# A change to a kernel

A Trainium2 kernel in Tile for eight cores. Each change is traced through the code before it is run; then its result is given, and at the end why.

## The inputs

From the reference program:

~~~python
D_MODEL = 1024
BATCH = 1
SEQ = 1024
DEPTH = 1
F32 = jnp.float32
N_META = 16
EPS = 1e-5
ROPE_THETA = 500000.0
ATT_HEADS = 8
ATT_KV_HEADS = 2
ATT_HEAD_DIM = 64
ATT_WIDTH = ATT_HEADS * ATT_HEAD_DIM
IDX_HEADS = 8
IDX_DIM = 32
IDX_SCALE = (IDX_DIM ** -0.5) * (IDX_HEADS ** -0.5)
TOPK_MAX = 256
Q_BLOCK = 128
HG_HEADS = 4
HG_DK = 128
HG_DV = 128
HG_KWIDTH = HG_HEADS * HG_DK
HG_WIDTH = HG_HEADS * HG_DV
HG_CHUNK = 64
N_EXPERTS = 32
TOP_K = 4
D_FF = 1024
SWIGLU_LIMIT = 7.0
SWIGLU_ALPHA = 1.702
MOE_BLOCK = 128
IN_SPLITS = (ATT_WIDTH, ATT_KV_HEADS * ATT_HEAD_DIM, ATT_KV_HEADS * ATT_HEAD_DIM,
             IDX_HEADS * IDX_DIM, IDX_DIM, IDX_HEADS,
             HG_KWIDTH, HG_KWIDTH, HG_WIDTH, HG_WIDTH, D_MODEL, D_MODEL)
IN_COLS = sum(IN_SPLITS)
kernel_name = "hybrid_dsa_hgrn2_moe_meta"
_drawn_inputs = setup_float32
def setup_float32(seed: int = 0) -> dict:
    key = jax.random.key(0)
    ks = jax.random.split(key, 20)
    D = D_MODEL
    def nrm(k, shape, scale):
        return jax.random.normal(k, shape, F32) * scale
    return {
        "x": nrm(ks[0], (BATCH, SEQ, D), 1.0),
        "meta_tokens": nrm(ks[1], (N_META, D), 1.0),
        "attn_norm_g": 1.0 + nrm(ks[2], (DEPTH, D), 0.01),
        "w_in": nrm(ks[3], (DEPTH, D, IN_COLS), D ** -0.5),
        "hgrn_norm_g": 1.0 + nrm(ks[4], (DEPTH, HG_WIDTH), 0.01),
        "w_up_attn": nrm(ks[5], (DEPTH, ATT_WIDTH, D), ATT_WIDTH ** -0.5),
        "w_up_hgrn": nrm(ks[6], (DEPTH, HG_WIDTH, D), HG_WIDTH ** -0.5),
        "w_out": nrm(ks[7], (DEPTH, D, D), D ** -0.5),
        "hgrn_lb_logits": nrm(ks[8], (DEPTH + 1, HG_KWIDTH), 0.5),
        "ffn_norm_g": 1.0 + nrm(ks[9], (DEPTH, D), 0.01),
        "router_w": nrm(ks[10], (DEPTH, D, N_EXPERTS), D ** -0.5),
        "router_b": nrm(ks[11], (DEPTH, N_EXPERTS), 0.01),
        "w_gate": nrm(ks[12], (DEPTH, N_EXPERTS, D, D_FF), D ** -0.5),
        "b_gate": nrm(ks[13], (DEPTH, N_EXPERTS, D_FF), 0.01),
        "w_up": nrm(ks[14], (DEPTH, N_EXPERTS, D, D_FF), D ** -0.5),
        "b_up": nrm(ks[15], (DEPTH, N_EXPERTS, D_FF), 0.01),
        "w_down": nrm(ks[16], (DEPTH, N_EXPERTS, D_FF, D), D_FF ** -0.5),
        "b_down": nrm(ks[17], (DEPTH, N_EXPERTS, D), 0.01),
        "final_norm_g": 1.0 + nrm(ks[18], (D,), 0.01),
    }
def setup_float32(seed=0):
    import zlib
    import numpy as np
    out = dict(_drawn_inputs(seed))
    spreads = {}
    factors = {'hgrn_norm_g': 2.882, 'b_gate': 8.0, 'b_up': 8.0, 'b_down': 8.0, 'final_norm_g': 5.808}
    for name, (base, spread) in spreads.items():
        noise = np.random.default_rng([zlib.crc32(name.encode()), seed]).standard_normal(out[name].shape)
        drawn = base * np.exp(spread * noise) if base else spread * noise
        out[name] = __import__('jax').numpy.asarray(drawn.astype(out[name].dtype))
    for name, factor in factors.items():
        out[name] = (out[name] * factor).astype(out[name].dtype)
    return out
def setup_inputs():
    return {k: jnp.asarray(v).astype(jnp.bfloat16) for k, v in setup_float32(0).items()}
~~~

## The kernel

This version passes the check below. Parts that the changes do not touch are left out, as marked.

~~~python
import numpy as np
import concourse.bass as bass
from concourse import mybir
from concourse.kernels.custom_comms import mesh
F32 = mybir.dt.float32
F16 = mybir.dt.float16
BF16 = mybir.dt.bfloat16
U32 = mybir.dt.uint32
U16 = mybir.dt.uint16
AF = mybir.ActivationFunctionType
ALU = mybir.AluOpType
AX = mybir.AxisListType
GROUPS = [list(range(8))]
EIGHT = ("core_a", "core_b", "hbm")
T = 128
NM = 16
NK = 1040
D = 1024
KT = 8
CAP = 192
CH = (128, CAP - 128)
NEG = -60000.0
N_BISECT = 15
N_BIS1 = 13
N_PRE = 3
W_OUT = 3
C_Q, C_K, C_V, C_IQ, C_IK, C_IW = 0, 512, 640, 768, 1024, 1056
C_HQ, C_HF, C_HI, C_HG, C_GA, C_GH = 1064, 1576, 2088, 2600, 3112, 4136
def input_shard_spec():
    return {
        "x": (None, EIGHT, None),
        "w_gate": (None, EIGHT, None, None),
        "w_up": (None, EIGHT, None, None),
        "w_down": (None, EIGHT, None, None),
        "b_gate": (None, EIGHT, None),
        "b_up": (None, EIGHT, None),
        "b_down": (None, EIGHT, None),
    }
DBG = None
def _rope_tables():
    pos = np.arange(1040, dtype=np.float32)
    def tab(d):
        rot = d // 4
        half = rot // 2
        inv = (np.float32(500000.0) ** (-np.arange(half, dtype=np.float32) * np.float32(2.0) / np.float32(rot))).astype(np.float32)
        ang = pos[:, None] * inv[None, :]
        return np.cos(ang).astype(np.float32), np.sin(ang).astype(np.float32)
    c64, s64 = tab(64)
    c32, s32 = tab(32)
    t = np.concatenate([c64, c64, -s64, s64, c32, c32, -s32, s32], axis=1)
    return np.ascontiguousarray(t.astype(np.float32))
def kernel(tc, ins, outs):
    nc = tc.nc
    V, S, G, PE, SY = nc.vector, nc.scalar, nc.gpsimd, nc.tensor, nc.sync
    out = outs[0]
    pid = nc.partition_id()
    def dbg(name, ap, dt=None):
        if DBG is None:
            return
        t = nc.dram_tensor("dbg_" + name, list(ap.shape), ap.dtype)
        SY.dma_start(out=t[tuple(slice(None) for _ in ap.shape)], in_=ap)
        DBG.append("dbg_" + name)
# ... lines 63 to 66 left out
    islot = np.tile(np.arange(256, dtype=np.float16)[None, :], (128, 1))
# ... lines 68 to 70 left out
    bm = (r[:, None] // 16 == np.arange(8)[None, :]).astype(np.float16)
    c16 = nc.inline_tensor(np.ascontiguousarray(np.concatenate([eye, lt, le, ones, islot, erep, bm], axis=1)), name="c16")
    p2 = np.tile((0.5 ** np.arange(1, N_BISECT + 1, dtype=np.float32))[None, :], (128, 1)).astype(np.float32)
    tok1 = (np.arange(8)[None, :] * 128 + r[:, None] + 1).astype(np.float32)
    pad = (1025 + r[:, None] + np.array([[0, 128]])).astype(np.float32)
    c32 = nc.inline_tensor(np.ascontiguousarray(np.concatenate([np.eye(128, dtype=np.float32), tok1, pad, np.tile(np.arange(8, dtype=np.float32)[None, :], (128, 1)), p2], axis=1)), name="c32")
    rope = nc.inline_tensor(_rope_tables(), name="rope_t")
    zall = nc.dram_tensor("zall", [1024, 1024], F16)
    ydr = [nc.dram_tensor("ydr%d" % i, [1024 + 192, 512], BF16) for i in range(2)]
    with tc.sbuf_pool(name="const", bufs=1) as cp, tc.sbuf_pool(name="keep", bufs=1) as kp, \
            tc.sbuf_pool(name="ew", bufs=N_PRE) as ew:
        C16 = cp.tile([128, 512 + 256 + 136], F16, name="C16")
        C32 = cp.tile([128, 146 + N_BISECT], F32, name="C32")
        ident, lt16, le16, ones16 = (C16[:, i * 128:(i + 1) * 128] for i in range(4))
        islot16 = C16[:, 512:768]
        ident32 = C32[:, 0:128]
        tok1c = C32[:, 128:136]
        pad2 = C32[:, 136:138]
        rank8 = C32[:, 138:146]
        pw2 = C32[:, 146:146 + N_BISECT]
# ... lines 91 to 93 left out
        def after(a, b, cls):
            tc.add_manual_dep(a.ins, b.ins.name, mybir.DependencyInfo(cls, mybir.DependencyReason.DATA), reason="order")
        def nosync(a, b):
            after(a, b, mybir.DependencyClass.NoSync)
        def bulk(out, in_, hold=None, w=W_OUT):
            d = SY.dma_start(out=out, in_=in_)
            for dep in ([hist[-w]] if len(hist) >= w else []) + ([hold] if hold is not None else []):
                after(d, dep, mybir.DependencyClass.Sync)
            hist.append(d)
        h = kp.tile([128, 1024], F32, name="h")
        esrc = []
        for e in range(4):
            for nm in ("w_gate", "w_up", "w_down"):
                esrc.append(ins[nm][0, e].rearrange("(k p) f -> p k f", p=128))
        ewt = {}
        def load_expert(i, pool, hold={}, w_out=W_OUT):
            w = ewt.get(i) or pool.tile([128, 8, 1024], BF16, name="wexp")
            for q in range(4):
                bulk(w[:, 2 * q:2 * q + 2, :], esrc[i][:, 2 * q:2 * q + 2, :], hold.get(q), w_out)
            ewt[i] = w
        bT = kp.tile([128, 120], F32, name="bT")
        with tc.sbuf_pool(name="pk", bufs=1) as pk, tc.sbuf_pool(name="wr", bufs=4) as wr, tc.sbuf_pool(name="r4", bufs=3) as r4, \
                tc.sbuf_pool(name="r2", bufs=10) as r2, tc.sbuf_pool(name="rh", bufs=6) as rh, \
                tc.psum_pool(name="ps2p", bufs=3) as ps2p, tc.psum_pool(name="ps1p", bufs=2) as ps1p:
            def ps1(shape, dt=F32):
                return ps1p.tile(shape, dt, name="ps1")
            def ps2():
                return ps2p.tile([128, 1024], F32, name="ps2")
            def f4(shape=(128, NK)):
                return r4.tile(list(shape), F32, name="f4", tag="f4")
            def t2(shape):
                return r2.tile(list(shape), F32, name="t2", tag="t2")
            def h2(shape, dt=F16):
                return rh.tile(list(shape), dt, name="h2", tag="h2")
            order = tc.manual_schedule(engines={mybir.EngineType.PE, mybir.EngineType.Activation, mybir.EngineType.DVE, mybir.EngineType.Pool, mybir.EngineType.SP})
            with order:
                xt = pk.tile([128, 1024], BF16, name="xt")
                mt = h2([16, 1024], BF16)
                qT = pk.tile([128, 4, 2, 128], F16, name="qT")
                iqT = pk.tile([128, 2, 4, 128], F16, name="iqT")
                G.memset(iqT[:], 0.0)
                G.memset(qT[:], 0.0)
                wz = pk.tile([128, 512], F16, name="wz")
                V.memset(wz[:], 0.0)
# ... lines 138 to 140 left out
                grow = pk.tile([8, 128], BF16, name="grow")
                vrow = pk.tile([120, 128], BF16, name="vrow")
                G.memset(vrow[0:8, :], 0.0)
                pidu = pk.tile([128, 1], U32, name="pidu")
                ropet = pk.tile([128, 48], F32, name="ropet")
                ropem = pk.tile([16, 48], F32, name="ropem")
                SY.dma_start(out=xt[:], in_=ins["x"][0])
                SY.dma_start(out=grow[:], in_=ins["attn_norm_g"][0].rearrange("(k p) -> k p", p=128))
                S.dma_start(out=C16[:], in_=c16[:, :])
                S.dma_start(out=mt[:], in_=ins["meta_tokens"][:, :])
                SY.dma_start(out=ropet[:], in_=rope[bass.ds(pid * 128 + 16, 128), :])
                win = ins["w_in"][0].rearrange("(k p) c -> p k c", p=128)
                def load_w(src, n, hold=None):
                    w = wr.tile([128, 8, 552], BF16, name="wa")
                    bulk(w[:, 0:4, 0:n], src[:, 0:4, :], hold)
                    bulk(w[:, 4:8, 0:n], src[:, 4:8, :])
                    return w
# ... lines 158 to 160 left out
                rwt = pk.tile([128, 8, 32], BF16, name="rwt")
                rbb = pk.tile([128, 32], BF16, name="rbb")
                hgb = pk.tile([128, 512], BF16, name="hgb")
                mhalf = cp.tile([128, 1], F32, name="mhalf")
                V.memset(mhalf[:], -0.5)
                pidf = kp.tile([128, 1], F32, name="pidf")
                pid128 = pk.tile([128, 1], F32, name="pid128")
                lbt = pk.tile([128, 4], F32, name="lbt")
                omh = pk.tile([128, 4], F32, name="omh")
                nomh = pk.tile([128, 4], F32, name="nomh")
                lbh = pk.tile([128, 4], F32, name="lbh")
                g2 = bT[:, 8:16]
                def rstd_of(src, n, sq, res, eps_n=1024.0):
                    S.activation(sq, src, AF.Square, accum_out=res)
                    op = V.tensor_scalar(res, res, 1.0 / eps_n, 1e-5, ALU.mult, ALU.add)
                    return G.tensor_tensor(res, res, mhalf[0:n, 0:1].to_broadcast([n, res.shape[1]]), ALU.pow)
                sqj = pk.tile([128, 1024], BF16, name="sqj")
                rs1 = pk.tile([128, 1], F32, name="rs1")
                rs1m = pk.tile([16, 1], F32, name="rs1m")
                xn = h2([128, 1024])
                xnm = h2([16, 1024])
                grf = pk.tile([8, 128], F16, name="grf")
# ... lines 183 to 197 left out
                g1t = pk.tile([128, 8], F32, name="g1t")
                V.tensor_copy(g1t[:], psg[:])
                xnT = pk.tile([128, 8, 144], F16, name="xnT")
# ... lines 201 to 205 left out
                for k in range(5, 8):
                    S.mul(xnT[:, k, 0:128], pt[:, k, :], g1t[:, k:k + 1])
                def proj_tok(ps, w, c0, n, meta=False):
                    cols = slice(128, 144) if meta else slice(0, 128)
                    for k in range(8):
                        PE.matmul(ps, lhsT=xnT[:, k, cols], rhs=w[:, k, c0:c0 + n], start=(k == 0), stop=(k == 7))
# ... lines 212 to 224 left out
                def rope_apply(dst, src, nh, d, tab, n, tg):
# ... lines 226 to 230 left out
                    a = pk.tile([n, nh, 2 * half], F32, name="ra" + tg)
                    b = pk.tile([n, nh, 2 * half], F32, name="rb" + tg)
# ... lines 233 to 237 left out
                kr = pk.tile([128, 2, 64], F16, name="kr")
                ii = pk.tile([128, 9, 32], F16, name="ii")
# ... lines 240 to 243 left out
                krep = pk.tile([128, 3, 128], F16, name="krep")
                V.tensor_copy(krep[:, 0:2, :].rearrange("p g (b d) -> p g b d", b=2), kr[:].unsqueeze(2).to_broadcast([128, 2, 2, 64]))
                V.tensor_copy(krep[:, 2, :].rearrange("p (b d) -> p b d", b=4), ii[:, 8:9, :].to_broadcast([128, 4, 32]))
                ksend = pk.tile([128, 512], F16, name="ksend")
# ... lines 248 to 252 left out
                gath = pk.tile([128, 8, 512], F16, name="gath")
# ... lines 254 to 273 left out
                dg = pk.tile([128, 8, 128], F16, name="dg")
                iw = pk.tile([128, 8], F32, name="iw")
                G.tensor_copy(iw[:], kvi[:, 544:552])
                G.tensor_tensor(dg[:], ident.unsqueeze(1).to_broadcast([128, 8, 128]), kvi[:, 544:552].unsqueeze(2).to_broadcast([128, 8, 128]), ALU.mult)
                scT = pk.tile([128, 4, 128], F16, name="scT")
                G.memset(scT[:], 0.0)
                zt = kp.tile([128, 1024], BF16, name="zt")
# ... lines 281 to 286 left out
                G.memset(one_r[:, :, 128:129], 0.0)
                def proj_feat(ps, w, c0, n):
                    for k in range(8):
                        PE.matmul(ps, lhsT=w[:, k, c0:c0 + 128], rhs=xnT[:, k, 0:n], start=(k == 0), stop=(k == 7))
# ... lines 291 to 293 left out
                kvm = pk.tile([16, 288], F32, name="kvm")
                S.copy(kvm[:], pmv[:])
                krm = pk.tile([16, 2, 64], F16, name="krm")
                rope_apply(krm, kvm[:, 0:128].rearrange("p (h d) -> p h d", d=64), 2, 64, ropem[:], 16, "km")
                ikm = pk.tile([16, 1, 32], F16, name="ikm")
                rope_apply(ikm, kvm[:, 256:288].rearrange("p (h d) -> p h d", d=32), 1, 32, ropem[:], 16, "im")
                krepm = pk.tile([16, 3, 128], F16, name="krepm")
# ... lines 301 to 313 left out
                kTm = pk.tile([128, 3, 16], F16, name="kTm")
                V.tensor_copy(kTm[:], pkm[:])
                vm = pk.tile([16, 128], F16, name="vm")
# ... lines 317 to 322 left out
                vrf = pk.tile([120, 128], F32, name="vrf")
# ... lines 324 to 326 left out
                mk = pk.tile([128, 8], F32, name="mk")
                V.tensor_scalar(mk[:], rank8, pidf[:], None, ALU.is_lt)
                nmk = pk.tile([128, 8], F32, name="nmk")
                V.tensor_scalar(nmk[:], mk[:], -1.0, 1.0, ALU.mult, ALU.add)
                cbias = pk.tile([128, 1024], F16, name="cbias")
                V.tensor_scalar(cbias[:], cb32[:, 0:1024], pid128[:], NEG, ALU.is_gt, ALU.mult)
                segs = ((0, 512), (512, 1024))
                def krhs(which, lo, hi):
                    return gath[:, lo // 128:hi // 128, which * 128:(which + 1) * 128]
                def kout(ps, lo, hi):
                    return ps[:, lo:hi].rearrange("p (a b) -> p a b", b=128)
                psS = ps2()
                mnx = pk.tile([128, 4], F32, name="mnx")
                mn, mx, tm1, tm2 = (mnx[:, i:i + 1] for i in range(4))
                def iqk(hh):
                    ph = ps2()
                    for lo, hi in segs:
                        PE.matmul(kout(ph, lo, hi), lhsT=iqT[:, hh // 4, hh % 4, :], rhs=krhs(2, lo, hi), start=True, stop=True)
                    return ph
# ... lines 346 to 348 left out
                for hh in range(8):
# ... lines 350 to 358 left out
                    if hh == 4:
                        rim = pk.tile([128, 8, 16], F32, name="rim")
                        S.activation(rim[:], pim[:], AF.Relu)
                        G.tensor_tensor(rim[:], rim[:], iw[:].unsqueeze(2).to_broadcast([128, 8, 16]), ALU.mult)
                        scm = pk.tile([128, 16], F32, name="scm")
# ... lines 364 to 369 left out
                    if hh == 5:
                        pvr = ps1([128, 128])
                        PE.matmul(pvr[:], lhsT=erep, rhs=vm[:], start=True, stop=True)
                        vrs = pk.tile([128, 128], F16, name="vrs")
                        S.copy(vrs[:], pvr[:])
                        vmb = pk.tile([128, 8, 64], F16, name="vmb")
# ... lines 376 to 398 left out
                wds = pk.tile([128, N_BISECT], F32, name="wds")
                V.tensor_scalar(wds[:], pw2, mx, None, ALU.mult)
                cand = pk.tile([128, N_BISECT + 1], F32, name="cand")
                cnt = pk.tile([128, N_BISECT], F32, name="cnt")
                stp = pk.tile([128, N_BISECT], F32, name="stp")
                bas = pk.tile([128, N_BISECT], F32, name="bas")
                junk = h2([128, NK], BF16)
                V.tensor_tensor(cand[:, 0:1], mn, wds[:, 0:1], ALU.add)
                def bisect(i):
                    V.tensor_scalar(junk[:], sc[:], cand[:, i:i + 1], None, ALU.is_ge, ALU.add, accum_out=cnt[:, i:i + 1])
                    nxt = min(i + 1, N_BISECT - 1)
                    V.tensor_tensor(bas[:, i:i + 1], cand[:, i:i + 1], wds[:, nxt:nxt + 1], ALU.subtract)
                    V.tensor_scalar(stp[:, i:i + 1], cnt[:, i:i + 1], 255.5, wds[:, i:i + 1], ALU.is_ge, ALU.mult)
                    V.tensor_tensor(cand[:, i + 1:i + 2], bas[:, i:i + 1], stp[:, i:i + 1], ALU.add)
# ... lines 413 to 429 left out
                vh = pk.tile([128, 512], F16, name="vh")
                vhm = pk.tile([16, 512], F16, name="vhm")
# ... lines 432 to 437 left out
                gs = pk.tile([128, 512], F16, name="gs")
                pgs = ps1([128, 512])
                proj_tok(pgs[:], w_hg, 0, 512)
                su = pk.tile([128, 520], U16, name="su")
# ... lines 442 to 455 left out
                gx = pk.tile([128, 512], F16, name="gx")
                S.activation(gx[:], pgs[:], AF.Copy, scale=0.5)
                sga = pk.tile([128, 8, 128], F16, name="sga")
                sgh = pk.tile([128, 8, 128], F16, name="sgh")
                def gate(i):
                    p = ps1([128, 4, 128])
                    for j in range(4):
                        proj_feat(p[:, j, :], w_g[i], j * 128, 128)
                    dst = sga if i >= 2 else sgh
                    q = i % 2
                    S.activation(dst[:, 4 * q:4 * q + 4, :], p[:], AF.Tanh, scale=0.5)
                kes = []
                gate(0)
                for i in range(4):
# ... lines 470 to 474 left out
                    if i == 1:
                        kdT = h2([128, 4, 128])
                        kdTm = pk.tile([16, 4, 128], F16, name="kdTm")
# ... lines 478 to 489 left out
                    if i == 3:
                        sall = pk.tile([128, 8, 520], U16, name="sall")
# ... lines 492 to 497 left out
                Stm = pk.tile([128, 4, 128], F16, name="Stm")
# ... lines 499 to 503 left out
                qe = pk.tile([128, 4, 128], F16, name="qe")
# ... lines 505 to 514 left out
                mb = h2([128, NK])
                V.tensor_scalar(mb[:], sc[:], cand[:, N_BISECT:N_BISECT + 1], -60000.0, ALU.is_lt, ALU.mult)
                dbg("sc", sc[:])
                dbg("mb", mb[:])
                dec = pk.tile([128, 7, 4], F32, name="dec")
# ... lines 520 to 523 left out
                wj = pk.tile([128, 7, 4], F32, name="wj")
# ... lines 525 to 541 left out
                def load_sq(src):
                    w = wr.tile([128, 4096], BF16, name="wa", tag="wa")
                    k = src.shape[1]
                    v = w[:].rearrange("p (k c) -> p k c", k=k)
                    bulk(v[:, 0:k // 2, :], src[:, 0:k // 2, :])
                    bulk(v[:, k // 2:k, :], src[:, k // 2:k, :])
                    return v
# ... lines 549 to 552 left out
                for i in range(3):
                    load_expert(i, ew)
                for yd in ydr:
                    for i in range(5):
                        n = 128 if i < 4 else 96
                        bulk(yd[i * 256:i * 256 + 2 * n, :].rearrange("(p a) c -> p (a c)", p=n), zt[0:n, :])
                g2b = pk.tile([128, 1024], BF16, name="g2b")
                bulk(g2b[:], ins["ffn_norm_g"][:, :].to_broadcast([128, 1024]))
                fgb = kp.tile([128, 1024], BF16, name="fgb")
                bulk(fgb[:], ins["final_norm_g"][:].unsqueeze(0).to_broadcast([128, 1024]))
                pwm4 = ps2()
                for i in range(6):
                    PE.matmul(pwm4[:, 0:512], lhsT=wz[:, 0:128], rhs=wz[:], start=True, stop=True)
# ... lines 566 to 569 left out
                lmm = pk.tile([128, 8, 16], F32, name="lmm")
                V.tensor_tensor(lmm[:], pml, mb[:, 1024:NK].unsqueeze(1).to_broadcast([128, 8, 16]), ALU.add)
                mm = pk.tile([128, 8], F32, name="mm")
                V.tensor_reduce(mm[:], lmm[:], AX.X, ALU.max)
                PE.matmul(pov[:, 0:512], lhsT=wz[:, 0:128], rhs=vmb[:].rearrange("p h d -> p (h d)"), start=True, stop=False, skip_group_check=True)
                nh = pk.tile([128, 8], F32, name="nh")
                hm = pk.tile([128, 8], F32, name="hm")
                sm = pk.tile([128, 8], F32, name="sm")
                def qk(hh):
                    ph = ps2()
                    for lo, hi in segs:
                        PE.matmul(kout(ph, lo, hi), lhsT=qT[:, hh // 2, hh % 2, :], rhs=krhs(hh // 4, lo, hi), start=True, stop=True)
                    return ph
# ... lines 583 to 585 left out
                def p_transpose(hh):
                    pp = pps_[hh] = ps1([128, 8, 128], F16)
                    for i in range(8):
                        PE.transpose(pp[:, i, :], Ps[hh][:, i * 128:(i + 1) * 128], ident)
                def p_copy(hh):
                    pT = pTs[hh] = h2([128, 8, 128])
                    if hh % 2:
                        S.copy(pT[:], pps_[hh][:])
                    else:
                        V.tensor_copy(pT[:], pps_[hh][:])
                def p_v(hh):
                    g = hh // 4
                    for i in range(8):
                        PE.matmul(pov[:, 64 * hh:64 * hh + 64], lhsT=pTs[hh][:, i, :], rhs=gath[:, i, 384 + 64 * g:384 + 64 * g + 64], start=False, stop=False, skip_group_check=True)
# ... lines 600 to 602 left out
                S16 = pk.tile([128, 4, 128], F16, name="S16")
                hr = pk.tile([128, 4], F32, name="hr")
# ... lines 605 to 607 left out
                def mix_h(q):
                    for j in range(4):
                        dt = q * 4 + j
                        for k in range(4):
                            PE.matmul(aux4[:, j, :], lhsT=wuh[:, k, dt * 128:(dt + 1) * 128], rhs=hgT[:, k, :], start=(k == 0), stop=(k == 3))
                def mix_e(q):
                    mv = mixa[:, q]
                    V.scalar_tensor_tensor(mv, sgh[:, 4 * q:4 * q + 4, :], 1.0, aux4, ALU.add, ALU.mult)
                def extra(hh):
                    if hh == 1:
                        PE.matmul(aux, lhsT=ident, rhs=Stm[:], start=True, stop=False)
                        for j in range(7):
                            PE.matmul(aux, lhsT=ident, rhs=sall[:, j, 0:512].bitcast(F16).rearrange("p (h e) -> p h e", h=4), start=False, stop=(j == 6))
# ... lines 621 to 641 left out
                for hh in range(8):
# ... lines 643 to 645 left out
                    P_ = Ps[hh] = h2([128, 1024])
# ... lines 647 to 656 left out
                nh8 = pk.tile([128, 8], F32, name="nh8")
                V.tensor_scalar(nh8[:], nh[:], 8.0, None, ALU.mult)
                V.tensor_tensor(lmm[:], lmm[:], nh8[:].unsqueeze(2).to_broadcast([128, 8, 16]), ALU.add)
                Pm = pk.tile([128, 8, 16], F16, name="Pm")
                S.activation(Pm[:], lmm[:], AF.Exp, scale=0.125)
                p_transpose(7)
                p_copy(6)
# ... lines 664 to 667 left out
                for i in range(4):
                    PE.transpose(aux16[:, i, :], hgr[:, i, :], ident)
                S.copy(hgT, aux16)
                pmT = ps1([128, 128], F16)
                PE.transpose(pmT[:], Pm[:].rearrange("p h m -> p (h m)"), ident)
                p_v(6)
                mix_h(0)
                PmT = pk.tile([128, 128], F16, name="PmT")
                S.copy(PmT[:], pmT[:])
                V.tensor_reduce(mm[:], Pm[:], AX.X, ALU.add)
                V.tensor_tensor(sm[:], sm[:], mm[:], ALU.add)
                V.reciprocal(sm[:], sm[:])
                p_v(7)
                PE.matmul(pov[:, 0:512], lhsT=PmT[:], rhs=vmb[:].rearrange("p h d -> p (h d)"), start=False, stop=True, skip_group_check=True)
                mix_e(0)
                att = pk.tile([128, 8, 64], F16, name="att")
                V.tensor_tensor(att[:], pov[:, 0:512].rearrange("p (h d) -> p h d", h=8), sm[:].unsqueeze(2).to_broadcast([128, 8, 64]), ALU.mult)
                mix_h(1)
                attT = pk.tile([128, 4, 128], F16, name="attT")
                p = ps1([128, 4, 128], F16)
                for i in range(4):
                    PE.transpose(p[:, i, :], att[:, 2 * i:2 * i + 2, :].rearrange("p h d -> p (h d)"), ident)
                V.tensor_copy(attT[:], p[:])
                mix_e(1)
# ... lines 692 to 704 left out
                    for q in range(2):
                        for k in range(4 * kq, 4 * kq + 4):
                            PE.matmul(phx[:, 512 * q:512 * q + 512], lhsT=mixT[:, k, :], rhs=wo[q][:, k, :], start=(k == 0), stop=(k == 7))
                for q in range(2):
                    V.scalar_tensor_tensor(h[:, 512 * q:512 * q + 512], phx[:, 512 * q:512 * q + 512], 0.5, xt[:, 512 * q:512 * q + 512], ALU.mult, ALU.add)
                dbg("h", h[:])
                rs2 = pk.tile([128, 1], F32, name="rs2")
                rstd_of(h[:], 128, sqj[:], rs2[:])
                rw2 = pk.tile([128, 8, 32], F32, name="rw2")
                V.tensor_tensor(rw2[:], rwt[:], g2.unsqueeze(2).to_broadcast([128, 8, 32]), ALU.mult)
                hT = f4([128, 8, 128])
                for q in range(2):
                    p = ps1([128, 4, 128])
                    for j in range(4):
                        k = 4 * q + j
                        PE.transpose(p[:, j, :], h[:, k * 128:(k + 1) * 128], ident32)
                    (S.copy if q else V.tensor_copy)(hT[:, 4 * q:4 * q + 4, :], p[:])
                pl = ps1([128, 32])
                for k in range(8):
                    PE.matmul(pl[:], lhsT=hT[:, k, :], rhs=rw2[:, k, :], start=(k == 0), stop=(k == 7))
                zv = zt[:].bitcast(F16)
                hold2 = V.scalar_tensor_tensor(zv, h[:], rs2[:], g2b[:], ALU.mult, ALU.mult)
                lg = pk.tile([128, 32], F32, name="lg")
                V.scalar_tensor_tensor(lg[:], pl[:], rs2[:], rbb[:], ALU.mult, ALU.add)
                m8 = pk.tile([128, 8], F32, name="m8")
                V.max(m8[:], lg[:])
                msk = pk.tile([128, 32], F32, name="msk")
                V.tensor_scalar(msk[:], lg[:], m8[:, 3:4], None, ALU.is_ge)
                nm1 = pk.tile([128, 1], F32, name="nm1")
                V.tensor_scalar(nm1[:], m8[:, 0:1], -1.0, None, ALU.mult)
                ex = pk.tile([128, 32], F32, name="ex")
                S.activation(ex[:], lg[:], AF.Exp, bias=nm1[:])
                gsum = pk.tile([128, 1], F32, name="gsum")
                V.tensor_tensor_reduce(ex[:], ex[:], msk[:], 1.0, 0.0, ALU.mult, ALU.add, gsum[:])
                V.reciprocal(gsum[:], gsum[:])
                gsend = kp.tile([128, 32], F32, name="gsend")
                V.tensor_scalar(gsend[:], ex[:], gsum[:], None, ALU.mult)
                dbg("gates", gsend[:])
                gall = kp.tile([128, 8, 32], F32, name="gall")
                with tc.collective(replica_groups=GROUPS, shared_outs=[gall[:], zall[:, :]], sems=2) as cc:
                    rz, rg_ = cc.sems
                    inc = cc.remote_dma_broadcast_einops(zall[:, 0:512], zv[:, 0:512], remote_sem=rz, repeat="R p f -> S (R p) f")
                    cc.wait_inc(rg_, cc.remote_dma_broadcast_einops(gall[:], gsend[:], remote_sem=rg_, repeat="R p f -> S p R f"), acquire=[gall[:]])
                    inc += cc.remote_dma_broadcast_einops(zall[:, 512:1024], zv[:, 512:1024], remote_sem=rz, repeat="R p f -> S (R p) f")
                    cc.wait_inc(rz, inc, acquire=[zall[:, :]])
        with tc.sbuf_pool(name="mo", bufs=1, reuse_waits="tile") as mo, tc.sbuf_pool(name="mx", bufs=4, reuse_waits="tile") as mxp, \
                tc.sbuf_pool(name="mw", bufs=2, reuse_waits="tile") as mw, tc.sbuf_pool(name="mys", bufs=4, reuse_waits="tile") as mys, tc.sbuf_pool(name="ew2", bufs=8 - N_PRE, reuse_waits="tile") as ew2, \
                tc.psum_pool(name="pg", bufs=5) as pgp, tc.psum_pool(name="pt", bufs=3) as ptp:
            def dyn(eng, ap, e):
                return ap.shape_from_register(shp[eng, e])
            def mm8(p, w, f, act, e):
                for k in range(8):
                    PE.matmul(dyn(PE, p, e), lhsT=w[:, k, f * 128:(f + 1) * 128], rhs=dyn(PE, act[:, k, :], e), start=(k == 0), stop=(k == 7))
            xeTs, aTs = {}, {}
            def x_in(e):
                xeT = xeTs[e] = mw.tile([128, 8, CAP], BF16, name="xeT")
                for c in range(2):
                    n = CH[c]
                    p = ptp.tile([128, 8, 128], F16, name="ptx")
                    for k in range(8):
                        PE.transpose(p[:, k, 0:n], xs[e, c][0:n, k * 128:(k + 1) * 128], ident[0:n, 0:n])
                    if c:
                        S.copy(xeT[:, :, 128 * c:128 * c + n], p[:, :, 0:n])
                    else:
                        V.tensor_copy(xeT[:, :, 128 * c:128 * c + n], p[:, :, 0:n])
                aTs[e] = mw.tile([128, 8, CAP], BF16, name="aT")
            def gate_up(e, q):
                wg, wu, xeT, aT = ewt[3 * e], ewt[3 * e + 1], xeTs[e], aTs[e]
                pg = pgp.tile([128, 2, CAP], F32, name="pg")
                pu = pgp.tile([128, 2, CAP], F32, name="pg")
                gg, uu, sg = gg2[q % 2], uu2[q % 2], sg2[q % 2]
                for j in range(2):
                    mm8(pg[:, j, :], wg, 2 * q + j, xeT, e)
                for j in range(2):
                    mm8(pu[:, j, :], wu, 2 * q + j, xeT, e)
                for j in range(2):
                    f = 2 * q + j
                    V.tensor_scalar(dyn(V, gg[:, j, :], e), dyn(V, pg[:, j, :], e), bT[:, 24 + e * 8 + f:25 + e * 8 + f], 7.0, ALU.add, ALU.min)
                S.activation(sg[:], gg[:], AF.Tanh, scale=0.851)
                for j in range(2):
                    f = 2 * q + j
                    S.activation(dyn(S, uu[:, j, :], e), dyn(S, pu[:, j, :], e), AF.Relu, bias=bT[:, 56 + e * 8 + f:57 + e * 8 + f])
                V.scalar_tensor_tensor(sg[:], sg[:], 1.0, gg[:], ALU.add, ALU.mult)
                V.tensor_scalar(uu[:], uu[:], 14.0, -6.0, ALU.min, ALU.add)
                V.tensor_tensor(aT[:, 2 * q:2 * q + 2, :], uu[:], sg[:], ALU.mult)
            def down(e, q):
                wd, aT, yT = ewt[3 * e + 2], aTs[e], yT2[e % 2]
                pd = pgp.tile([128, 2, CAP], F32, name="pg")
                for j in range(2):
                    mm8(pd[:, j, :], wd, 2 * q + j, aT, e)
                for j in range(2):
                    f = 2 * q + j
                    S.activation(dyn(S, yT[:, f, :], e), dyn(S, pd[:, j, :], e), AF.Identity, scale=0.5, bias=bT[:, 88 + e * 8 + f:89 + e * 8 + f])
            def y_out(e, k0, k1):
                yT = yT2[e % 2]
                first = {}
                for c in range(2):
                    n = CH[c]
                    p = ptp.tile([128, 8, 128], F16, name="ptx")
                    for k in range(k0, k1):
                        PE.transpose(p[0:n, k, :], yT[:, k, 128 * c:128 * c + n], ident)
                    ys = mys.tile([128, 1024], BF16, name="ys")
                    V.tensor_scalar(ys[0:n, 128 * k0:128 * k1], p[0:n, k0:k1, :].rearrange("p k f -> p (k f)"), gsl[0:n, e, c:c + 1], None, ALU.mult)
                    for i in range(k0 // 4, k1 // 4):
                        d = G.indirect_dma_start(out=ydr[i][:, :], out_offset=bass.IndirectOffsetOnAxis(ap=ixs[0:n, e, c:c + 1], axis=0),
                                             in_=ys[0:n, 512 * i:512 * i + 512], in_offset=None, compute_op=ALU.add)
                        if c:
                            tc.declare_no_dep(d.ins, first[i].ins, reason="rows of different slots")
                        first[i] = d
            def slots(e):
                oh = ohs[e % 2]
                for t in range(8):
                    d = V.tensor_scalar(oh[:, t, :], islot16, posm[:, t, e:e + 1], None, ALU.is_equal)
                    g_ = d if t == 0 else g_
                pix = ptp.tile([128, 2, 2], F32, name="ptx")
                for c in range(2):
                    for t in range(8):
                        PE.matmul(pix[:, c, :], lhsT=oh[:, t, 128 * c:128 * c + 128], rhs=tg[:, t, e, :], start=(t == 0), stop=(t == 7))
                V.scalar_tensor_tensor(ixt[:, e, :], pix[:, :, 0], 0.5, pad2, ALU.is_lt, ALU.mult)
                V.scalar_tensor_tensor(ixf[:, e, :], pix[:, :, 0], -1.0, ixt[:, e, :], ALU.add, ALU.add)
                V.tensor_scalar(ixg[:, e, :], ixf[:, e, :], 1023.0, None, ALU.min)
                V.tensor_copy(ixs[:, e, :], ixf[:, e, :])
                V.tensor_copy(gsl[:, e, :], pix[:, :, 1])
                for c in range(2):
                    xs[e, c] = mxp.tile([128, 1024], F16, name="xs")
                    G.indirect_dma_start(out=xs[e, c][0:CH[c], :], out_offset=None, in_=zall[:, :],
                                              in_offset=bass.IndirectOffsetOnAxis(ap=ixg[0:CH[c], e, c:c + 1], axis=0))
                return g_
            def widths(eng):
                for e in range(4):
                    rg = eng.value_load(cnu[0:1, e:e + 1], min_val=1, max_val=CAP)
                    sr = eng.shape_register(e)
                    eng.move_shape([sr], [[(1, rg)]])
                    shp[eng, e] = sr
            shp = {}
            with tc.manual_schedule(engines={mybir.EngineType.PE, mybir.EngineType.Activation, mybir.EngineType.DVE}):
                oh8 = mo.tile([128, 8], F32, name="oh8")
                V.tensor_scalar(oh8[:], rank8, pidf[:], None, ALU.is_equal)
                gt = mo.tile([128, 8, 4, 8], F32, name="gt")
                V.tensor_tensor(gt[:].rearrange("p t e c -> p t c e"), gall[:].rearrange("p t (c e) -> p t c e", e=4),
                                oh8[:].unsqueeze(1).unsqueeze(3).to_broadcast([128, 8, 8, 4]), ALU.mult)
                go = mo.tile([128, 8, 4], F32, name="go")
                V.tensor_reduce(go[:], gt[:], AX.X, ALU.add)
                m16 = mo.tile([128, 8, 4], F16, name="m16")
                V.tensor_scalar(m16[:], go[:], 0.0, None, ALU.is_gt)
                tg = mo.tile([128, 8, 4, 2], F16, name="tg")
                V.tensor_copy(tg[:, :, :, 0], tok1c.unsqueeze(2).to_broadcast([128, 8, 4]))
                V.tensor_copy(tg[:, :, :, 1], go[:])
                pps = ptp.tile([128, 8, 4], F32, name="ptx")
                PE.matmul(pps[:], lhsT=lt16, rhs=m16[:], start=True, stop=False)
                for i in range(7):
                    PE.matmul(pps[:, i + 1:8, :], lhsT=ones16, rhs=m16[:, i:i + 1, :].to_broadcast([128, 7 - i, 4]), start=False, stop=(i == 6))
                pcn = ptp.tile([128, 4], F32, name="ptx")
                for i in range(8):
                    PE.matmul(pcn[:], lhsT=ones16, rhs=m16[:, i, :], start=(i == 0), stop=(i == 7))
                posm = mo.tile([128, 8, 4], F32, name="posm")
                V.scalar_tensor_tensor(posm[:], pps[:], 1.0, m16[:], ALU.add, ALU.mult)
                hold4 = V.tensor_scalar(posm[:], posm[:], -1.0, None, ALU.add)
                cnf = mo.tile([128, 4], F32, name="cnf")
                V.tensor_scalar(cnf[:], pcn[:], float(CAP), 1.0, ALU.min, ALU.max)
                cnu = mo.tile([128, 4], U32, name="cnu")
                V.tensor_copy(cnu[:], cnf[:])
                gsl = mo.tile([128, 4, 2], F32, name="gsl")
                ixs = mo.tile([128, 4, 2], U32, name="ixs")
                ixg = mo.tile([128, 4, 2], U32, name="ixg")
                ixf = mo.tile([128, 4, 2], F32, name="ixf")
                ixt = mo.tile([128, 4, 2], F32, name="ixt")
                gg2, uu2, sg2 = ([mo.tile([128, 2, CAP], F16, name="%s%d" % (nm, i)) for i in range(2)] for nm in ("gg", "uu", "sg"))
                yT2 = [mo.tile([128, 8, CAP], F16, name="yT%d" % i) for i in range(2)]
                xs = {}
                ohs = [mo.tile([128, 8, 256], F16, name="oh%d" % i) for i in range(2)]
                ewt[7] = ew2.tile([128, 8, 1024], BF16, name="wexp")
                load_expert(3, ew2, {3: hold4})
                slots(0)
                for eng in (PE, S, V):
                    widths(eng)
                for tl in gg2 + uu2 + sg2 + yT2:
                    G.memset(tl[:], 0.0)
                hold6 = slots(1)
                load_expert(4, ew2, {0: hold4, 1: hold6})
                for i in range(5, 12):
                    load_expert(i, ew if 8 <= i < 8 + N_PRE else ew2)
                x_in(0)
                for e in range(4):
                    for q in range(4):
                        gate_up(e, q)
                        if e < 2 and q == 1:
                            slots(e + 2)
                        if e and q == 1:
# ... lines 894 to 903 left out
                pwm5 = pgp.tile([128, 2, CAP], F32, name="pg")
                for i in range(30):
                    PE.matmul(pwm5[:].rearrange("p a b -> p (a b)"), lhsT=ident, rhs=yT2[0][:, 0:2, :], start=True, stop=True)
                rat, oat = (ew2.tile([128, 8, 1024], BF16, name="wexp") for _ in range(2))
                ra, oall = ([t[:, 4 * i:4 * i + 4, :].rearrange("p a (b c) -> p (a b) c", b=2) for i in range(2)] for t in (rat, oat))
                with tc.collective(replica_groups=GROUPS, shared_outs=[rat[:]], sems=2) as cc:
                    for i in range(2):
                        inc = cc.remote_dma_broadcast_einops(ra[i], ydr[i][0:1024, :], remote_sem=cc.sems[i], rearrange="R (S p) c -> S p R c")
                        cc.wait_inc(cc.sems[i], inc, acquire=[ra[i]])
                idb = mo.tile([128, 128], BF16, name="idb")
                V.tensor_copy(idb[:], ident)
                sq2 = mo.tile([128, 1024], BF16, name="sq2")
                rs3 = mo.tile([128, 2], F32, name="rs3")
                for i in range(2):
                    hs = h[:, 512 * i:512 * i + 512]
                    pc = ptp.tile([128, 512], F32, name="ptx")
# ... lines 920 to 926 left out
                ob = mo.tile([128, 1024], BF16, name="ob")
                with tc.collective(replica_groups=GROUPS, shared_outs=[oat[:]], sems=2) as cc:
                    for i in range(2):
                        cs = slice(512 * i, 512 * i + 512)
# ... lines 931 to 933 left out
                for i in range(2):
                    cs = slice(512 * i, 512 * i + 512)
                    SY.dma_start(out=out[0].rearrange("(r p) d -> p r d", p=128)[:, :, cs], in_=oall[i])
~~~

## The check

Each version is built for the chip and then run in the instruction-level simulator with its race detector on. The run must end, and the outputs must be finite and agree with the reference within bounds. A version can fail by a data race, a semaphore race, a deadlock, NaN or inf, wrong values, a read of memory that it has not written, or a refusal by the build. The simulator fills memory that was never written with NaN and refuses most reads of bytes that still belong to an earlier tile. Tile gives a tile its slot at its first write; tiles of one tag take their slots in the order in which the code first writes them, while other ready work may be reordered; a deadlock over slots is found when the kernel is built. The race detector takes semaphore waits and drains, with what follows from them, as order. Queue order serves between TensorE's matmuls and transposes, except in the row-tile case below; on another engine it does not order a compute instruction's write after an earlier compute instruction's read, whatever the distance. It also counts as data races, when nothing orders them, two engines on one PSUM bank and 32-partition quadrant, reads included; two matmuls from different row tiles of one tiling mode into one bank and quadrant; and two Pool instructions in which different Q7 cores both read or both write the same 16 partitions, the cores being counted from each operand's start partition. A wait on an engine's compute instruction covers its earlier compute instructions. Most reads of SBUF or PSUM bytes last written under another tensor's name are refused, padding included.

## Change 1, to the kernel above

~~~diff
--- before.py
+++ after.py
@@ -128,6 +128,15 @@
             order = tc.manual_schedule(engines={mybir.EngineType.PE, mybir.EngineType.Activation, mybir.EngineType.DVE, mybir.EngineType.Pool, mybir.EngineType.SP})
             with order:
                 xt = pk.tile([128, 1024], BF16, name="xt")
+                rs2 = pk.tile([128, 1], F32, name="rs2")
+                rw2 = pk.tile([128, 8, 32], F32, name="rw2")
+                lg = pk.tile([128, 32], F32, name="lg")
+                m8 = pk.tile([128, 8], F32, name="m8")
+                msk = pk.tile([128, 32], F32, name="msk")
+                nm1 = pk.tile([128, 1], F32, name="nm1")
+                ex = pk.tile([128, 32], F32, name="ex")
+                gsum = pk.tile([128, 1], F32, name="gsum")
+                g2b = pk.tile([128, 1024], BF16, name="g2b")
                 mt = h2([16, 1024], BF16)
                 qT = pk.tile([128, 4, 2, 128], F16, name="qT")
                 iqT = pk.tile([128, 2, 4, 128], F16, name="iqT")
@@ -556,7 +565,6 @@
                     for i in range(5):
                         n = 128 if i < 4 else 96
                         bulk(yd[i * 256:i * 256 + 2 * n, :].rearrange("(p a) c -> p (a c)", p=n), zt[0:n, :])
-                g2b = pk.tile([128, 1024], BF16, name="g2b")
                 bulk(g2b[:], ins["ffn_norm_g"][:, :].to_broadcast([128, 1024]))
                 fgb = kp.tile([128, 1024], BF16, name="fgb")
                 bulk(fgb[:], ins["final_norm_g"][:].unsqueeze(0).to_broadcast([128, 1024]))
@@ -708,9 +716,7 @@
                 for q in range(2):
                     V.scalar_tensor_tensor(h[:, 512 * q:512 * q + 512], phx[:, 512 * q:512 * q + 512], 0.5, xt[:, 512 * q:512 * q + 512], ALU.mult, ALU.add)
                 dbg("h", h[:])
-                rs2 = pk.tile([128, 1], F32, name="rs2")
                 rstd_of(h[:], 128, sqj[:], rs2[:])
-                rw2 = pk.tile([128, 8, 32], F32, name="rw2")
                 V.tensor_tensor(rw2[:], rwt[:], g2.unsqueeze(2).to_broadcast([128, 8, 32]), ALU.mult)
                 hT = f4([128, 8, 128])
                 for q in range(2):
@@ -724,17 +730,11 @@
                     PE.matmul(pl[:], lhsT=hT[:, k, :], rhs=rw2[:, k, :], start=(k == 0), stop=(k == 7))
                 zv = zt[:].bitcast(F16)
                 hold2 = V.scalar_tensor_tensor(zv, h[:], rs2[:], g2b[:], ALU.mult, ALU.mult)
-                lg = pk.tile([128, 32], F32, name="lg")
                 V.scalar_tensor_tensor(lg[:], pl[:], rs2[:], rbb[:], ALU.mult, ALU.add)
-                m8 = pk.tile([128, 8], F32, name="m8")
                 V.max(m8[:], lg[:])
-                msk = pk.tile([128, 32], F32, name="msk")
                 V.tensor_scalar(msk[:], lg[:], m8[:, 3:4], None, ALU.is_ge)
-                nm1 = pk.tile([128, 1], F32, name="nm1")
                 V.tensor_scalar(nm1[:], m8[:, 0:1], -1.0, None, ALU.mult)
-                ex = pk.tile([128, 32], F32, name="ex")
                 S.activation(ex[:], lg[:], AF.Exp, bias=nm1[:])
-                gsum = pk.tile([128, 1], F32, name="gsum")
                 V.tensor_tensor_reduce(ex[:], ex[:], msk[:], 1.0, 0.0, ALU.mult, ALU.add, gsum[:])
                 V.reciprocal(gsum[:], gsum[:])
                 gsend = kp.tile([128, 32], F32, name="gsend")
@@ -748,7 +748,7 @@
                     inc += cc.remote_dma_broadcast_einops(zall[:, 512:1024], zv[:, 512:1024], remote_sem=rz, repeat="R p f -> S (R p) f")
                     cc.wait_inc(rz, inc, acquire=[zall[:, :]])
         with tc.sbuf_pool(name="mo", bufs=1, reuse_waits="tile") as mo, tc.sbuf_pool(name="mx", bufs=4, reuse_waits="tile") as mxp, \
-                tc.sbuf_pool(name="mw", bufs=2, reuse_waits="tile") as mw, tc.sbuf_pool(name="mys", bufs=4, reuse_waits="tile") as mys, tc.sbuf_pool(name="ew2", bufs=8 - N_PRE, reuse_waits="tile") as ew2, \
+                tc.sbuf_pool(name="mw", bufs=2, reuse_waits="tile") as mw, tc.sbuf_pool(name="mys", bufs=4, reuse_waits="tile") as mys, tc.sbuf_pool(name="ov", bufs=1, reuse_waits="tile") as ov, tc.sbuf_pool(name="ew2", bufs=8 - N_PRE, reuse_waits="tile") as ew2, \
                 tc.psum_pool(name="pg", bufs=5) as pgp, tc.psum_pool(name="pt", bufs=3) as ptp:
             def dyn(eng, ap, e):
                 return ap.shape_from_register(shp[eng, e])
@@ -837,6 +837,72 @@
                     eng.move_shape([sr], [[(1, rg)]])
                     shp[eng, e] = sr
             shp = {}
+            def overflow():
+                posr = mo.tile([128, 8, 4], F32, name="posr")
+                cru = mo.tile([128, 4], U32, name="cru")
+                crp = mo.tile([128, 4], F32, name="crp")
+                oh = ov.tile([128, 8, 128], F16, name="o_oh")
+                x_ = ov.tile([128, 1024], F16, name="o_x")
+                xT = ov.tile([128, 8, 128], BF16, name="o_xT")
+                a_ = ov.tile([128, 8, 128], BF16, name="o_a")
+                wst = [ov.tile([128, 8, 128], BF16, name="o_w%d" % i) for i in range(2)]
+                yT, ys = oh, x_
+                ysb = ov.tile([128, 1024], BF16, name="o_ys")
+                gg, uu, sg = (mo.tile([128, 128], F16, name="o_" + nm) for nm in ("g", "u", "s"))
+                of = mo.tile([128, 3], F32, name="o_ixf")
+                ou = mo.tile([128, 2], U32, name="o_ixu")
+                V.tensor_scalar(posr[:], posm[:], -float(CAP), None, ALU.add)
+                def mm(p, w, act):
+                    for k in range(8):
+                        PE.matmul(p, lhsT=w[:, k, :], rhs=act[:, k, :], start=(k == 0), stop=(k == 7))
+                with tc.For_i(0, -(-(1024 - CAP) // 128)) as _:
+                    V.tensor_scalar(crp[:], crm[:], 0.0, None, ALU.max)
+                    V.tensor_copy(cru[:], crp[:])
+                    for e in range(4):
+                        rv = nc.values_load(cru[0:1, e:e + 1], min_val=0, max_val=1024)
+                        with tc.If(rv > 0):
+                            for t in range(8):
+                                V.tensor_scalar(oh[:, t, :], islot16[:, 0:128], posr[:, t, e:e + 1], None, ALU.is_equal)
+                            pix = ptp.tile([128, 2], F32, name="ptx")
+                            for t in range(8):
+                                PE.matmul(pix[:], lhsT=oh[:, t, :], rhs=tg[:, t, e, :], start=(t == 0), stop=(t == 7))
+                            V.tensor_scalar(of[:, 0:1], pix[:, 0:1], 0.5, pad2[:, 0:1], ALU.is_lt, ALU.mult)
+                            V.scalar_tensor_tensor(of[:, 1:2], pix[:, 0:1], -1.0, of[:, 0:1], ALU.add, ALU.add)
+                            V.tensor_scalar(ou[:, 0:1], of[:, 1:2], 1023.0, None, ALU.min)
+                            V.tensor_copy(ou[:, 1:2], of[:, 1:2])
+                            V.tensor_copy(of[:, 2:3], pix[:, 1:2])
+                            G.indirect_dma_start(out=x_[:], out_offset=None, in_=zall[:, :], in_offset=bass.IndirectOffsetOnAxis(ap=ou[:, 0:1], axis=0))
+                            p = ptp.tile([128, 8, 128], F16, name="ptx")
+                            for k in range(8):
+                                PE.transpose(p[:, k, :], x_[:, k * 128:(k + 1) * 128], ident)
+                            V.tensor_copy(xT[:], p[:])
+                            for f in range(8):
+                                ps = []
+                                for i in range(2):
+                                    SY.dma_start(out=wst[i][:], in_=esrc[3 * e + i][:, :, f * 128:(f + 1) * 128])
+                                    pg = pgp.tile([128, 128], F32, name="pg")
+                                    mm(pg[:], wst[i], xT)
+                                    ps.append(pg)
+                                V.tensor_scalar(gg[:], ps[0][:], bT[:, 24 + e * 8 + f:25 + e * 8 + f], 7.0, ALU.add, ALU.min)
+                                S.activation(sg[:], gg[:], AF.Tanh, scale=0.851)
+                                S.activation(uu[:], ps[1][:], AF.Relu, bias=bT[:, 56 + e * 8 + f:57 + e * 8 + f])
+                                V.scalar_tensor_tensor(sg[:], sg[:], 1.0, gg[:], ALU.add, ALU.mult)
+                                V.tensor_scalar(uu[:], uu[:], 14.0, -6.0, ALU.min, ALU.add)
+                                V.tensor_tensor(a_[:, f, :], uu[:], sg[:], ALU.mult)
+                            for f in range(8):
+                                SY.dma_start(out=wst[f % 2][:], in_=esrc[3 * e + 2][:, :, f * 128:(f + 1) * 128])
+                                pd = pgp.tile([128, 128], F32, name="pg")
+                                mm(pd[:], wst[f % 2], a_)
+                                S.activation(yT[:, f, :], pd[:], AF.Identity, scale=0.5, bias=bT[:, 88 + e * 8 + f:89 + e * 8 + f])
+                            p = ptp.tile([128, 8, 128], F16, name="ptx")
+                            for k in range(8):
+                                PE.transpose(p[:, k, :], yT[:, k, :], ident)
+                            V.tensor_scalar(ysb[:], p[:].rearrange("p k f -> p (k f)"), of[:, 2:3], None, ALU.mult)
+                            for i in range(2):
+                                G.indirect_dma_start(out=ydr[i][:, :], out_offset=bass.IndirectOffsetOnAxis(ap=ou[:, 1:2], axis=0),
+                                                     in_=ysb[:, 512 * i:512 * i + 512], in_offset=None, compute_op=ALU.add)
+                    V.tensor_scalar(posr[:], posr[:], -128.0, None, ALU.add)
+                    V.tensor_scalar(crm[:], crm[:], -128.0, None, ALU.add)
             with tc.manual_schedule(engines={mybir.EngineType.PE, mybir.EngineType.Activation, mybir.EngineType.DVE}):
                 oh8 = mo.tile([128, 8], F32, name="oh8")
                 V.tensor_scalar(oh8[:], rank8, pidf[:], None, ALU.is_equal)
@@ -862,6 +928,12 @@
                 hold4 = V.tensor_scalar(posm[:], posm[:], -1.0, None, ALU.add)
                 cnf = mo.tile([128, 4], F32, name="cnf")
                 V.tensor_scalar(cnf[:], pcn[:], float(CAP), 1.0, ALU.min, ALU.max)
+                cmx = mo.tile([128, 1], F32, name="cmx")
+                V.tensor_reduce(cmx[:], pcn[:], AX.X, ALU.max)
+                cmu = mo.tile([128, 1], U32, name="cmu")
+                V.tensor_copy(cmu[:], cmx[:])
+                crm = mo.tile([128, 4], F32, name="crm")
+                V.tensor_scalar(crm[:], pcn[:], -float(CAP), None, ALU.add)
                 cnu = mo.tile([128, 4], U32, name="cnu")
                 V.tensor_copy(cnu[:], cnf[:])
                 gsl = mo.tile([128, 4, 2], F32, name="gsl")
@@ -884,6 +956,10 @@
                 load_expert(4, ew2, {0: hold4, 1: hold6})
                 for i in range(5, 12):
                     load_expert(i, ew if 8 <= i < 8 + N_PRE else ew2)
+            rmax = nc.values_load(cmu[0:1, 0:1], min_val=0, max_val=1024)
+            with tc.If(rmax > CAP):
+                overflow()
+            with tc.manual_schedule(engines={mybir.EngineType.PE, mybir.EngineType.Activation, mybir.EngineType.DVE}):
                 x_in(0)
                 for e in range(4):
                     for q in range(4):
~~~

### Trace

1. The diff, hunk by hunk.
   - Nine `pk` tiles (`rs2` through `gsum`, and `g2b`) have their `tile()` calls moved to the top. Names, shapes and pool are unchanged.
   - The old calls are deleted; every write and read of those tiles stays in place.
   - A pool `ov` (bufs=1) is added between `mys` and `ew2`.
   - `overflow()` is defined: new `mo` and `ov` tiles, a 7-trip `For_i`, and four inner `If` blocks using PSUM tags `ptx` and `pg`.
   - `cmx`, `cmu` and `crm` are derived from `pcn`.
   - The second manual schedule is cut in two, with `values_load(cmu)` and `If(rmax > CAP)` between the parts.

2. Moved tiles. Does any read now come before its first write? `g2b` is first written by `bulk(g2b[:], ...)` and read in `hold2`. `rs2` is first written by the Square activation's `accum_out`. `lg`, `m8`, `msk`, `nm1`, `ex`, `gsum` and `rw2` are each written by the instruction that followed the deleted line. A slot is taken at first write and each name has one tile, so no tag order changes.

3. Space in the last phase grows by `ov` plus small `mo` tiles. Bytes per partition, with 32-byte padding:
   - `const`: 1824 + 672 + 32 = 2528.
   - `keep`: 4096 + 480 + 32 + 2048 + 2048 + 128 + 1024 = 9856.
   - `ew`: 3 x 16384 = 49152. `ew2`: 5 x 16384 = 81920.
   - `mx` 8192, `mw` 2 x 2 x 3072 = 12288, `mys` 8192.
   - `ov`: `o_oh`, `o_x`, `o_xT`, `o_a`, two `o_w` and `o_ys`, seven of 2048 = 14336.
   - Old printed `mo`: 1728 for the small tiles, 4608 for `gg`/`uu`/`sg`, 6144 for `yT`, 8192 for `oh`, 4384 for `idb`, `sq2`, `rs3` and `ob` = 25056.
   - New `mo`: `posr` 128, `cru` 32, `crp` 32, three of 256, `of` 32, `ou` 32, `cmx`, `cmu` and `crm` 96 = 1120.

   The sum is 212640. The Trainium skill's SBUF page leaves about 208 KiB (about 212,800 bytes), so about 200 bytes remain. Tiles created in lines left out could use that margin; the printed ones fit.

4. PSUM. `pgp` has five slots and `ptp` three, at most eight banks. The new `pg` tiles are 512 bytes, while the existing `pg` is 2 x 192 x 4 = 1536 bytes. `p` as [128, 8, 128] F16 is 2048 bytes, one bank. No new tag is added, so the count stays at eight.

5. The three new readers of the counts. `cnf`, `cmx` and `crm` read `pcn` on VectorE after its eight matmuls, the last with `stop=(i == 7)`. Each has one PSUM tensor input and an SBUF output, as the PSUM page allows. `lhsT=ones16` puts the same count on all partitions, so `cmu[0:1, 0:1]` holds this core's largest expert count, an integer of at most 1024, which agrees with `max_val=1024`. `pps`, `pcn` and the first `pix` occupy the three `ptx` slots; the second `pix` reuses the first slot after `posm` has been formed.

6. Is the branch entered? 1024 tokens x 4 choices over 32 experts average 128 per expert, and CAP is 192. The true counts are not on paper, so the body is traced as well.

7. Overflow arithmetic.
   - First trip: `posr` is position minus 192. The first excess token gives 0 and matches column 0 of `islot16[:, 0:128]`; a non-member has -1 - 192 = -193 and matches nothing.
   - Trip 4 starts after subtracting 3 x 128, so it takes positions 576 to 703.
   - Trip 7 takes 960 to 1087, which covers 1023. The trip count is ceil(832/128) = 7.
   - An empty slot has `pix` 0, so `of[:, 0:1]` is 1025 + p and the index is 1024 + p, from 1024 to 1151, inside the 1216 rows of `ydr`. A real token t gives t + 1 - 1 = t. The gather index is clamped to 1023.

   Indices of real tokens are unique, and so are the pad rows, so one scatter never repeats a destination.

8. Operand rules in the body. `x_` and `yT` are F16 with the F16 `ident`, giving F16 transposes in PSUM. `mm` pairs BF16 weights with BF16 `xT` or `a_`. PoolE gathers and scatters only SBUF and DRAM. `yT` is `oh` itself, so its bytes keep one name; its earlier readers are the `pix` matmuls, which Tile orders before the new ACT writes. `ysb` is fully written before the scatters. `ys = x_` has no use. Nothing illegal shows.

9. Could the accumulating scatters collide with those of `y_out`? The DMA page warns that a write landing between an accumulate's read and write is lost. Both name `ydr[i]`, so Tile records the dependency; `declare_no_dep` covers only `d` against `first[i]`, two scatters of one `y_out` call. The zero fill by `bulk(yd...)` is on the same tensor as well. Ordered.

10. Does cutting the schedule create a slot cycle? `load_expert(8)` to `(10)` stand before the `If` and need `ew` slots of experts' weights 0 to 2, whose readers (`gate_up(0, q)`, `down(0, q)`) stand after it. Weight 11 likewise needs an `ew2` slot read later. SP is not in `engines={PE, Activation, DVE}`, so these DMAs need not be placed in source order. The body accesses `wst`, `esrc`, `ydr`, `zall`, `tg`, `posr` and `bT`; none depends on weights 8 to 11. The `If` is one scheduling unit that forbids interleaving inside it, which does not require all earlier text to precede it. Thus SP can pass the `If`, then issue load 8 once the reads are done. A scheduler that closed the block at the `If` would find a cycle. The Trainium skill does not say, so this is the largest residual doubt.

11. State crossing the `If`. Shape registers in `shp` are set by `widths` on PE, ACT and DVE before it and used after it; the body calls neither `shape_register` nor `move_shape`. `xs` gathers in flight are awaited later by `x_in`. Semaphores inside the branch are Tile's own, and the body has no hand-written wait. `cru` is rewritten on each trip, after the full back-edge barrier.

12. Weighing. No printed line gives a wrong value, an unwritten read or an unordered access. The riskiest access is the conditional accumulation into `ydr`, closed by Tile's tracking of that tensor. The doubts, in order, are early prefetch loads crossing the `If` (a build-time deadlock) and the margin of about 200 bytes (a refusal). Neither follows from the printed lines, so a pass is forecast.

Verdict before the run: it passes the check (chance of passing: 69 in 100).

### Result

The version passed the check.

## Why change 1 passed

A near version deadlocked:

~~~text
concourse.bass_interp.DeadlockException: Deadlock detected!
Tile o_u_1851 (needed by I-1942, InstActivation from kernel.py::888) is waiting for a slot of tag 'o_u' (without tag= or offset=, a tile's tag is its name) of pool 'mo' (bufs=1); all of that tag's slots are held by o_u_1854.
Tile pg_2009 (needed by I-2010, InstMatmult from kernel.py::857) is waiting for a slot of tag 'pg' (without tag= or offset=, a tile's tag is its name) of pool 'pg' (bufs=5); all of that tag's slots are held by pg_1931, pg_1957, pg_1973, pg_1983, pg_1999.
If the tiles on a line above must be live at the same time, raise bufs= for their tag or give some of them another tag.
[cut]
~~~

From that version to this one:

~~~diff
--- before.py
+++ after.py
@@ -850,6 +850,6 @@
                 ysb = ov.tile([128, 1024], BF16, name="o_ys")
                 gg, uu, sg = (mo.tile([128, 128], F16, name="o_" + nm) for nm in ("g", "u", "s"))
-                of = mo.tile([128, 3], F32, name="o_f")
-                ou = mo.tile([128, 2], U32, name="o_u")
+                of = mo.tile([128, 3], F32, name="o_ixf")
+                ou = mo.tile([128, 2], U32, name="o_ixu")
                 V.tensor_scalar(posr[:], posm[:], -float(CAP), None, ALU.add)
                 def mm(p, w, act):
~~~

The place it could most easily have broken is the tag names inside `overflow()`. A tile without `tag=` or `offset=` takes its name as tag, and `mo` has `bufs=1`, so two live tiles of one name in `mo` need two slots.

The activation scratch is named by `"o_" + nm` for `nm` in `("g", "u", "s")`, which gives `o_g`, `o_u` and `o_s`. In the near version the index tile was `ou = mo.tile([128, 2], U32, name="o_u")`, the same tag as `uu`. `ou` is written first, and the final scatters still need `ou[:, 1:2]`, while `uu` must be written in between by `S.activation(uu[:], ps[1][:], AF.Relu, ...)`. That activation waits for the slot `ou` holds, and `ou` is released only after scatters that depend on that activation.

The message matches: `o_u_1851`, needed by an InstActivation, waits for the slot held by `o_u_1854`. The `pg` line likely follows from it: gate and up products that nothing has read yet pile up until five `pg` tiles are held.

Here the names are `o_ixf` and `o_ixu`, so no tag is shared. The rule comes from the language's tag rule and the message. Renaming `o_f` mattered to no collision, since no other printed tile has that name.

On a chip. No chip run of this version is shown, and a pass in the simulator leaves that open.

The trace in hindsight. The forecast was right, but no step compared the new tile names, the place where the near version broke; step 4's "No new tag is added" speaks of PSUM only.

Step 5 is false in "The three new readers of the counts": only `cmx` and `crm` are new, since `cnf` already read `pcn` before the change. Step 10's "SP can pass the `If`, then issue load 8 once the reads are done" was a guess about the scheduler when written; the pass agrees with it. The pass settles that no slot cycle arises there, and that the space fits.

Step 3's sum of the printed tiles recounts to 212640, leaving about 200 bytes. Step 6 left open whether the branch runs; the pass does not settle it.

To carry over. When a helper adds tiles to a pool with bufs=1, list every name, including names built from strings, and check that no two tiles alive together share a tag.
